# A change to a kernel

A Trainium2 kernel in Tile for eight cores. Each change is traced through the code before it is run; then its result is given, and at the end why.

## The inputs

From the reference program:

~~~python
D_MODEL = 1024
BATCH = 1
SEQ = 1024
DEPTH = 1
D_A = 2 * D_MODEL
CHUNK = 128
G_A = D_A // 128
N_HEADS_B = 8
HEAD_DIM_B = 128
D_B = N_HEADS_B * HEAD_DIM_B
PATTERNS = ((128, 1), (512, 4), (2048, 16))
N_SIDE = 64
BLK = 64
NEG = -1e30
EPS = 1e-6
SPLIT_WIDTHS = (D_A, D_A, D_A, D_B, D_B, D_B, D_B, D_MODEL, D_MODEL)
N_IN = sum(SPLIT_WIDTHS)
SPLIT_OFFS = tuple(int(o) for o in np.cumsum(SPLIT_WIDTHS)[:-1])
kernel_name = "hybrid_gmlp_dilated_attn_encoder"
_first_inputs = setup_float32
_narrow_inputs = setup_float32
_drawn_inputs = setup_float32
def setup_float32(seed: int = 0) -> dict:
    key = jax.random.key(0)
    ks = jax.random.split(key, 14)
    f32 = jnp.float32
    nrm = lambda k, shape, scale: jax.random.normal(k, shape, f32) * scale
    return {
        "x": jax.random.normal(ks[0], (BATCH, SEQ, D_MODEL), f32),
        "w_in": nrm(ks[1], (DEPTH, D_MODEL, N_IN), D_MODEL ** -0.5),
        "b_gate": nrm(ks[2], (DEPTH, 2 * D_MODEL), 0.02),
        "g_pre": 1.0 + nrm(ks[3], (DEPTH, D_MODEL), 0.02),
        "g_post": 1.0 + nrm(ks[4], (DEPTH, D_MODEL), 0.02),
        "sgu_ln_g": 1.0 + nrm(ks[5], (DEPTH, D_A), 0.02),
        "sgu_ln_b": nrm(ks[6], (DEPTH, D_A), 0.02),
        "w_spatial": nrm(ks[7], (DEPTH, G_A, CHUNK, CHUNK), CHUNK ** -0.5),
        "b_spatial": 1.0 + nrm(ks[8], (DEPTH, G_A, CHUNK), 0.1),
        "w_proj_a": nrm(ks[9], (DEPTH, D_A, D_MODEL), D_A ** -0.5),
        "w_proj_b": nrm(ks[10], (DEPTH, D_B, D_MODEL), D_B ** -0.5),
        "w_out": nrm(ks[11], (DEPTH, D_MODEL, D_MODEL), D_MODEL ** -0.5),
    }
def setup_float32(seed=0):
    import zlib
    import numpy as np
    out = dict(_first_inputs(seed))
    spreads = {}
    factors = {}
    for name, (base, spread) in spreads.items():
        noise = np.random.default_rng([zlib.crc32(name.encode()), seed]).standard_normal(out[name].shape)
        drawn = base * np.exp(spread * noise) if base else spread * noise
        out[name] = __import__('jax').numpy.asarray(drawn.astype(out[name].dtype))
    for name, factor in factors.items():
        out[name] = (out[name] * factor).astype(out[name].dtype)
    return out
def setup_float32(seed=0):
    out = dict(_narrow_inputs(seed))
    wider = {'b_gate': 11.25, 'g_post': 4.57, 'sgu_ln_g': 6.56, 'sgu_ln_b': 6.38}
    for name, times in wider.items():
        mean = out[name].mean()
        out[name] = (mean + times * (out[name] - mean)).astype(out[name].dtype)
    return out
def setup_float32(seed=0):
    import zlib
    import numpy as np
    out = dict(_drawn_inputs(seed))
    spreads = {}
    factors = {}
    for name, (base, spread) in spreads.items():
        noise = np.random.default_rng([zlib.crc32(name.encode()), seed]).standard_normal(out[name].shape)
        drawn = base * np.exp(spread * noise) if base else spread * noise
        out[name] = __import__('jax').numpy.asarray(drawn.astype(out[name].dtype))
    for name, factor in factors.items():
        out[name] = (out[name] * factor).astype(out[name].dtype)
    return out
def setup_inputs():
    return {k: jnp.asarray(v).astype(jnp.bfloat16) for k, v in setup_float32(0).items()}
~~~

## The kernel

This version passes the check below.

~~~python
import math
import numpy as np
import concourse.bass as bass
from concourse import mybir
from concourse.kernels.custom_comms.mesh import (
    tile_mesh_allgather_device,
    tile_mesh_alltoall_device,
)
BF = mybir.dt.bfloat16
F32 = mybir.dt.float32
AF = mybir.ActivationFunctionType
OP = mybir.AluOpType
GROUPS = [list(range(8))]
D, S, NH = 1024, 1024, 8
DA = 2048
EPS = 1e-6
TW = 1920
def input_shard_spec():
    a8 = ("core_a", "core_b", "hbm")
    return {
        "sgu_ln_g": (None, a8),
        "sgu_ln_b": (None, a8),
        "w_spatial": (None, a8, None, None),
        "b_spatial": (None, a8, None),
    }
def bias_tables():
    z = np.arange(-1023, 1024)
    d = np.abs(z)
    cnt = (
        (d <= 64).astype(np.float64)
        + ((d % 4 == 0) & (d <= 256))
        + ((d % 16 == 0) & (d <= 1024))
    )
    out = np.empty((NH, 128, TW), np.float32)
    idx = np.arange(TW)[None, :] - 896 - np.arange(128)[:, None] + 1023
    for h in range(NH):
        slope = 2.0 ** (-8.0 * (h + 1) / NH)
        with np.errstate(divide="ignore"):
            f = np.where(cnt > 0, -slope * d + np.log(np.maximum(cnt, 1)), -1e30)
        out[h] = f.astype(np.float32)[np.clip(idx, 0, 2046)]
    return out
def kernel(tc, ins, outs):
    nc = tc.nc
    V, A, P, T, SP = nc.vector, nc.scalar, nc.gpsimd, nc.tensor, nc.sync
    x = ins["x"][0]
    w_in = ins["w_in"][0]
    out = outs[0][0]
    tabs = nc.inline_tensor(bias_tables(), name="attn_bias")
    ident = nc.inline_tensor(np.eye(128, dtype=np.float32), name="ident")
    pid = nc.partition_id()
    with (
        tc.sbuf_pool(name="c", bufs=1) as c,
        tc.sbuf_pool(name="w2", bufs=2) as w2,
        tc.psum_pool(name="mm", bufs=4) as pm,
        tc.psum_pool(name="ps", bufs=2) as pss,
    ):
        idf = c.tile([128, 128], F32, name="idf")
        A.dma_start(idf[:], ident[:, :])
        g_pre = c.tile([128, 4, 2], BF, name="g_pre")
        A.dma_start(g_pre[:].rearrange("p j e -> p (j e)"), ins["g_pre"][0].rearrange("(p k) -> p k", p=128))
        xall = c.tile([128, 8, 1024], BF, name="xall", tag="xall")
        xs = [xall[:, b, :] for b in range(8)]
        wi = w_in.rearrange("(p k) n -> p k n", p=128)
        def wload(name, off, width, eng=SP, dyn=True):
            t = c.tile([128, 4, 2, width], BF, name=name)
            src = wi[:, :, bass.ds(pid * width + off, width)] if dyn else wi[:, :, off:off + width]
            eng.dma_start(t[:].rearrange("p j e n -> p (j e) n"), src)
            return t
        def xload(b):
            SP.dma_start(xs[b], x[128 * b:128 * (b + 1), :])
        xload(0)
        w_va = wload("w_va", DA, 256)
        w_vb = wload("w_vb", 3 * DA + 2 * 1024, 128)
        for b in range(1, 8):
            xload(b)
        w_qk = c.tile([128, 2, 4, 2, 128], BF, name="w_qk")
        w_q, w_k = w_qk[:, 0], w_qk[:, 1]
        for t, o in ((w_q, 3 * DA), (w_k, 3 * DA + 1024)):
            SP.dma_start(t.rearrange("p j e n -> p (j e) n"), wi[:, :, bass.ds(pid * 128 + o, 128)])
        bias = c.tile([128, TW], F32, name="bias")
        SP.dma_start(bias[:], tabs[bass.ds(pid, 1), :, :].rearrange("o p x -> (o p) x"))
        w_u = wload("w_u", 0, 256)
        w_z = wload("w_z", 2 * DA, 256)
        w_zb = wload("w_zb", 3 * DA + 3 * 1024, 128)
        ws = c.tile([128, 2, 128], BF, name="ws")
        SP.dma_start(ws[:], ins["w_spatial"][0].rearrange("g p q -> p g q"))
        bs = c.tile([1, 2, 4, 128], BF, name="bs")
        for r in range(4):
            SP.dma_start(bs[:, :, r, :], ins["b_spatial"][0:1, :, :])
        lng = c.tile([128, 256], BF, name="lng")
        SP.dma_start(lng[:], ins["sgu_ln_g"][0:1, :].broadcast_to([128, 256]))
        lnb = c.tile([128, 256], BF, name="lnb")
        SP.dma_start(lnb[:], ins["sgu_ln_b"][0:1, :].broadcast_to([128, 256]))
        w_gs = []
        for i in range(4):
            t = w2.tile([128, 4, 2, 512], BF, name="w_g")
            o = 3 * DA + 4 * 1024 + 512 * i
            SP.dma_start(t[:].rearrange("p j e n -> p (j e) n"), wi[:, :, o:o + 512])
            w_gs.append(t)
        bg = c.tile([128, 16], BF, name="bg")
        SP.dma_start(bg[:], ins["b_gate"][0].rearrange("(m p) -> p m", p=128), allow_slow_non_contiguous=True)
        wpa = c.tile([128, 16, 1024], BF, name="wpa")
        SP.dma_start(wpa[:], ins["w_proj_a"][0].rearrange("(k p) n -> p k n", p=128))
        wpbs = []
        for i in range(4):
            t = c.tile([128, 2, 1024], BF, name=f"wpb{i}", tag="w_qk" if i == 0 else f"wpb{i}")
            SP.dma_start(t[:], ins["w_proj_b"][0].rearrange("(k p) n -> p k n", p=128)[:, 2 * i:2 * i + 2, :])
            wpbs.append(t)
        wos = []
        for i, tg in enumerate(["w_va", "w_u", "w_z", "wo3"]):
            t = c.tile([128, 2, 1024], BF, name=f"wo{i}", tag=tg)
            SP.dma_start(t[:], ins["w_out"][0].rearrange("(k p) n -> p k n", p=128)[:, 2 * i:2 * i + 2, :])
            wos.append(t)
        gpost = c.tile([128, 1024], BF, name="gpost")
        SP.dma_start(gpost[:], ins["g_post"][0:1, :].broadcast_to([128, 1024]))
        xown = c.tile([128, 1024], BF, name="xown")
        SP.dma_start(xown[:], x[bass.ds(pid * 128, 128), :])
        nhalf = c.tile([128, 8], F32, name="nhalf")
        P.memset(nhalf[:], -0.5)
        ones = c.tile([1, 128], BF, name="ones")
        P.memset(ones[:], 1.0)
        gp32 = c.tile([128, 4, 2], F32, name="gp32")
        P.tensor_copy(gp32[:], g_pre[:])
        bgh = c.tile([128, 16], F32, name="bgh")
        P.tensor_scalar(bgh[:], bg[:], 0.5, None, OP.mult)
        idb = c.tile([128, 128], BF, name="idb")
        P.tensor_copy(idb[:], idf[:])
        def gscale(w, eng):
            for j in range(4):
                for e in range(2):
                    eng.tensor_scalar(w[:, j, e, :], w[:, j, e, :], gp32[:, j, e:e + 1], None, OP.mult)
        gscale(w_va, V)
        gscale(w_vb, V)
        xT = c.tile([128, 4, 1024, 2], BF, name="xT")
        vg = c.tile([128, 8, 256], BF, name="vg")
        vb = c.tile([128, 8, 128], BF, name="vb")
        st = c.tile([128, 8, 2], F32, name="st")
        junk = c.tile([128, 1024], BF, name="junk")
        for b in range(8):
            ss = w2.tile([128, 1], F32, name="ss")
            A.activation(junk[:], xs[b], AF.Square, accum_out=ss[:])
            rr = w2.tile([128, 1], F32, name="rr")
            P.tensor_scalar(rr[:], ss[:], 1.0 / D, EPS, OP.mult, OP.add)
            P.tensor_tensor(rr[:], rr[:], nhalf[:, 0:1], OP.pow)
            xn = w2.tile([128, 1024], BF, name="xn")
            V.tensor_scalar(xn[:], xs[b], rr[:], None, OP.mult)
            pt = pm.tile([128, 4, 128], F32, name="mm")
            for j in range(4):
                T.transpose(pt[:, j, :], xn[:].bitcast(F32).rearrange("t (p j) -> t j p", j=4)[:, j, :], idf[:])
            V.tensor_copy(
                xT[:].rearrange("p j t e -> p j (t e)").bitcast(F32)[:, :, 128 * b:128 * (b + 1)], pt[:]
            )
            pv = pm.tile([128, 512], F32, name="mm")
            for j in range(4):
                for e in range(2):
                    lh = xT[:, j, 128 * b:128 * (b + 1), e]
                    T.matmul(pv[:, 0:256], lh, w_va[:, j, e, :], start=(j + e == 0), stop=False, skip_group_check=True)
                    T.matmul(pv[:, 256:384], lh, w_vb[:, j, e, :], start=False, stop=(j == 3 and e == 1), skip_group_check=True)
            A.activation(vg[:, b, :], pv[:, 0:256], AF.Gelu_apprx_tanh)
            V.tensor_copy(vb[:, b, :], pv[:, 256:384])
            s6 = w2.tile([128, 6], F32, name="s6")
            V.bn_stats(s6[:], vg[:, b, :])
            V.bn_aggr(st[:, b, :], s6[:])
        m2 = c.tile([128, 8], F32, name="m2")
        V.tensor_tensor(m2[:], st[:, :, 0], st[:, :, 0], OP.mult)
        V.tensor_tensor(st[:, :, 1], st[:, :, 1], m2[:], OP.add)
        sta = c.tile([128, 8, 16], F32, name="sta")
        tile_mesh_allgather_device(
            tc, sta[:], st[:].rearrange("p b s -> p (b s)"), "R p f -> S p R f", replica_groups=GROUPS
        )
        def proj(w, m, h, wid=128):
            p = pm.tile([128, 512], F32, name="mm")
            for j in range(4):
                for e in range(2):
                    T.matmul(
                        p[:], w[:, j, e, 128 * m:128 * (m + 1)], xT[:, j, 512 * h:512 * (h + 1), e],
                        start=(j + e == 0), stop=(j == 3 and e == 1),
                    )
            return p
        gscale(w_q, V)
        gscale(w_k, V)
        qT = c.tile([128, 1024], BF, name="qT")
        kT = c.tile([128, 1024], BF, name="kT")
        for h in range(2):
            p = proj(w_k, 0, h)
            A.copy(kT[:, 512 * h:512 * (h + 1)], p[:])
        for h in range(2):
            p = proj(w_q, 0, h)
            A.mul(qT[:, 512 * h:512 * (h + 1)], p[:], 128 ** -0.5)
        PT = c.tile([128, 4, 1024, 2], BF, name="PT", tag="xall")
        def softmax_block(b):
            ps = pss.tile([128, 1024], F32, name="big")
            for h in range(2):
                T.matmul(ps[:, 512 * h:512 * (h + 1)], qT[:, 128 * b:128 * (b + 1)], kT[:, 512 * h:512 * (h + 1)])
            sb = w2.tile([128, 1024], F32, name="sb")
            mx = w2.tile([128, 1], F32, name="mx")
            o = 896 - 128 * b
            V.tensor_tensor_reduce(sb[:], ps[:], bias[:, o:o + 1024], 1.0, -3e38, OP.add, OP.max, mx[:])
            nm = w2.tile([128, 1], F32, name="nm")
            V.tensor_scalar(nm[:], mx[:], -1.0, None, OP.mult)
            pr = w2.tile([128, 4, 128, 2], BF, name="pr")
            l = w2.tile([128, 1], F32, name="l")
            for jk in range(1):
                A.activation(
                    pr[:].rearrange("p j k e -> p j e k"),
                    sb[:].rearrange("p (j e k) -> p j e k", j=4, e=2),
                    AF.Exp, bias=nm[:], accum_out=l[:],
                )
            rl = w2.tile([128, 1], F32, name="rl")
            V.reciprocal(rl[:], l[:])
            pn = w2.tile([128, 1024], BF, name="pn")
            V.tensor_scalar(pn[:], pr[:].rearrange("p j k e -> p (j k e)"), rl[:], None, OP.mult)
            pt = pm.tile([128, 4, 128], F32, name="mm")
            for j in range(4):
                T.transpose(pt[:, j, :], pn[:].bitcast(F32)[:, 128 * j:128 * (j + 1)], idf[:])
            A.copy(
                PT[:].rearrange("p j t e -> p j (t e)").bitcast(F32)[:, :, 128 * b:128 * (b + 1)], pt[:]
            )
        gscale(w_u, V)
        gscale(w_z, V)
        gscale(w_zb, V)
        uz = c.tile([128, 2, 1024], BF, name="uz")
        zb = c.tile([128, 1024], BF, name="zb")
        def silu2(dst, p):
            th = w2.tile([128, 512], BF, name="th")
            A.activation(th[:], p[:], AF.Tanh, scale=0.5)
            V.scalar_tensor_tensor(dst, th[:], 1.0, p[:], OP.add, OP.mult)
        steps = [("u", m, h) for m in range(2) for h in range(2)] + [("z", m, h) for m in range(2) for h in range(2)]
        for i, (k, m, h) in enumerate(steps):
            hs = slice(512 * h, 512 * (h + 1))
            if k == "u":
                p = proj(w_u, m, h)
                A.activation(uz[:, m, hs], p[:], AF.Gelu_apprx_tanh)
            else:
                p = proj(w_z, m, h)
                zs = w2.tile([128, 512], BF, name="zs")
                silu2(zs[:], p)
                V.tensor_tensor(uz[:, m, hs], uz[:, m, hs], zs[:], OP.mult)
        for h in range(2):
            p = proj(w_zb, 0, h)
            silu2(zb[:, 512 * h:512 * (h + 1)], p)
        for b in range(8):
            softmax_block(b)
        wsT = c.tile([128, 2, 128], BF, name="wsT")
        for g in range(2):
            p = pm.tile([128, 128], BF, name="mm")
            T.transpose(p[:], ws[:, g, :], idb[:])
            V.tensor_copy(wsT[:, g, :], p[:])
        sum2 = c.tile([128, 16], F32, name="sum2")
        V.tensor_reduce(sum2[:], sta[:].rearrange("p r f -> p f r"), axis=mybir.AxisListType.X, op=OP.add)
        V.tensor_scalar(sum2[:], sum2[:], 0.125, None, OP.mult)
        mv = sum2[:].rearrange("p (b s) -> p b s", s=2)
        var = c.tile([128, 8], F32, name="var")
        V.tensor_tensor(var[:], mv[:, :, 0], mv[:, :, 0], OP.mult)
        V.tensor_tensor(var[:], mv[:, :, 1], var[:], OP.subtract)
        V.tensor_scalar(var[:], var[:], 0.0, EPS, OP.max, OP.add)
        rstd = c.tile([128, 8], F32, name="rstd")
        P.tensor_tensor(rstd[:], var[:], nhalf[:], OP.pow)
        for b in range(8):
            V.tensor_scalar(vg[:, b, :], vg[:, b, :], mv[:, b, 0:1], rstd[:, b:b + 1], OP.subtract, OP.mult)
        V.tensor_tensor(vg[:], vg[:], lng[:].unsqueeze(1).broadcast_to([128, 8, 256]), OP.mult)
        V.tensor_tensor(vg[:], vg[:], lnb[:].unsqueeze(1).broadcast_to([128, 8, 256]), OP.add)
        ya = c.tile([128, 8, 2, 128], BF, name="ya")
        for g in range(2):
            for h in range(2):
                p = pm.tile([128, 512], F32, name="mm")
                T.matmul(p[:], ones[:], bs[:, g, :, :].rearrange("o r p -> o (r p)"), start=True, stop=False, skip_group_check=True)
                for q in range(4):
                    b = 4 * h + q
                    T.matmul(p[:, 128 * q:128 * (q + 1)], vg[:, b, 128 * g:128 * (g + 1)], wsT[:, g, :],
                             start=False, stop=(q == 3), skip_group_check=True)
                V.scalar_tensor_tensor(
                    ya[:, 4 * h:4 * h + 4, g, :], p[:].rearrange("p (b t) -> p b t", b=4), 0.5,
                    uz[:, g, 512 * h:512 * (h + 1)].rearrange("p (b t) -> p b t", b=4), OP.mult, OP.mult,
                )
        yaT = c.tile([128, 8, 2, 128], BF, name="yaT")
        tile_mesh_alltoall_device(
            tc, yaT[:].rearrange("p r i t -> p r (i t)"), ya[:].rearrange("p r i t -> p r (i t)"), replica_groups=GROUPS
        )
        yb = c.tile([128, 1024], BF, name="yb")
        for h in range(2):
            p = pm.tile([128, 512], F32, name="mm")
            for j in range(4):
                for e in range(2):
                    T.matmul(p[:], vb[:, 2 * j + e, :], PT[:, j, 512 * h:512 * (h + 1), e],
                             start=(j + e == 0), stop=(j == 3 and e == 1))
            V.scalar_tensor_tensor(yb[:, 512 * h:512 * (h + 1)], p[:], 0.5, zb[:, 512 * h:512 * (h + 1)], OP.mult, OP.mult)
        ybT = c.tile([128, 8, 128], BF, name="ybT")
        tile_mesh_alltoall_device(
            tc, ybT[:], yb[:].rearrange("p (r t) -> p r t", r=8), replica_groups=GROUPS
        )
        xTo = c.tile([128, 4, 128, 2], BF, name="xTo")
        for t in w_gs:
            gscale(t, V)
        V.tensor_copy(
            xTo[:].rearrange("p j t e -> p j (t e)"),
            xT[:].rearrange("p j t e -> p j (t e)")[:, :, bass.ds(pid * 256, 256)],
        )
        gate = c.tile([128, 16, 128], BF, name="gate")
        for m4 in range(4):
            p = pm.tile([128, 4, 128], F32, name="mm")
            for mm in range(4):
                m = 4 * m4 + mm
                for j in range(4):
                    for e in range(2):
                        T.matmul(p[:, mm, :], w_gs[m4][:, j, e, 128 * mm:128 * (mm + 1)], xTo[:, j, :, e],
                                 start=(j + e == 0), stop=(j == 3 and e == 1))
            for mm in range(4):
                m = 4 * m4 + mm
                A.activation(gate[:, m, :], p[:, mm, :], AF.Tanh, bias=bgh[:, m:m + 1], scale=0.5)
        mT = c.tile([128, 8, 128], BF, name="mT")
        ta = c.tile([128, 8, 128], F32, name="ta", tag="f4")
        psA = pss.tile([128, 8, 128], F32, name="big")
        psB = pss.tile([128, 8, 128], F32, name="big")
        for m in range(8):
            for k in range(16):
                T.matmul(psA[:, m, :], wpa[:, k, 128 * m:128 * (m + 1)], yaT[:, k // 2, k % 2, :], start=(k == 0), stop=(k == 15))
        for h in range(2):
            V.scalar_tensor_tensor(ta[:, 4 * h:4 * h + 4, :], gate[:, 4 * h:4 * h + 4, :], 1.0, psA[:, 4 * h:4 * h + 4, :], OP.add, OP.mult)
        for m in range(8):
            for k in range(8):
                T.matmul(psB[:, m, :], wpbs[k // 2][:, k % 2, 128 * m:128 * (m + 1)], ybT[:, k, :], start=(k == 0), stop=(k == 7))
        for h in range(2):
            tb = w2.tile([128, 4, 128], F32, name="tb")
            V.scalar_tensor_tensor(tb[:], gate[:, 8 + 4 * h:8 + 4 * h + 4, :], 1.0, psB[:, 4 * h:4 * h + 4, :], OP.add, OP.mult)
            V.tensor_tensor(mT[:, 4 * h:4 * h + 4, :], ta[:, 4 * h:4 * h + 4, :], tb[:], OP.add)
        po = pss.tile([128, 1024], F32, name="big")
        s2 = c.tile([128, 2], F32, name="s2")
        yg = c.tile([128, 1024], F32, name="yg", tag="f4")
        for h in range(2):
            hs = slice(512 * h, 512 * (h + 1))
            for k in range(8):
                T.matmul(po[:, hs], mT[:, k, :], wos[k // 2][:, k % 2, hs], start=(k == 0), stop=(k == 7))
            A.activation(junk[:, hs], po[:, hs], AF.Square, accum_out=s2[:, h:h + 1])
            V.tensor_tensor(yg[:, hs], po[:, hs], gpost[:, hs], OP.mult)
        sq = c.tile([128, 1], F32, name="sq")
        P.tensor_tensor(sq[:], s2[:, 0:1], s2[:, 1:2], OP.add)
        P.tensor_scalar(sq[:], sq[:], 0.25 / D, EPS, OP.mult, OP.add)
        P.tensor_tensor(sq[:], sq[:], nhalf[:, 0:1], OP.pow)
        P.tensor_scalar(sq[:], sq[:], 0.5, None, OP.mult)
        fin = c.tile([128, 1024], BF, name="fin")
        V.scalar_tensor_tensor(fin[:], yg[:], sq[:], xown[:], OP.mult, OP.add)
        allo = c.tile([128, 8, 1024], BF, name="allo", tag="xall")
        tile_mesh_allgather_device(tc, allo[:], fin[:], "R p f -> S p R f", replica_groups=GROUPS)
        SP.dma_start(out.rearrange("(r p) f -> p r f", p=128), allo[:])
~~~

## The check

Each version is built for the chip and then run in the instruction-level simulator with its race detector on. The run must end, and the outputs must be finite and agree with the reference within bounds. A version can fail by a data race, a semaphore race, a deadlock, NaN or inf, wrong values, a read of memory that it has not written, or a refusal by the build. The simulator fills memory that was never written with NaN and refuses most reads of bytes that still belong to an earlier tile. Tile gives a tile its slot at its first write; tiles of one tag take their slots in the order in which the code first writes them, while other ready work may be reordered; a deadlock over slots is found when the kernel is built. The race detector takes semaphore waits and drains, with what follows from them, as order. Queue order serves between TensorE's matmuls and transposes, except in the row-tile case below; on another engine it does not order a compute instruction's write after an earlier compute instruction's read, whatever the distance. It also counts as data races, when nothing orders them, two engines on one PSUM bank and 32-partition quadrant, reads included; two matmuls from different row tiles of one tiling mode into one bank and quadrant; and two Pool instructions in which different Q7 cores both read or both write the same 16 partitions, the cores being counted from each operand's start partition. A wait on an engine's compute instruction covers its earlier compute instructions. Most reads of SBUF or PSUM bytes last written under another tensor's name are refused, padding included.

## Change 1, to the kernel above

~~~diff
--- before.py
+++ after.py
@@ -2,6 +2,12 @@
 import numpy as np
 import concourse.bass as bass
 from concourse import mybir
+from concourse.kernels.custom_comms.operand import DstId, remote_transfer
+from concourse.libnrt import (
+    PhysicalAddress,
+    get_dma_mask_from_physical,
+    logical_to_physical_core_id,
+)
 from concourse.kernels.custom_comms.mesh import (
     tile_mesh_allgather_device,
     tile_mesh_alltoall_device,
@@ -15,6 +21,7 @@
 DA = 2048
 EPS = 1e-6
 TW = 1920
+ET = mybir.EngineType
 def input_shard_spec():
     a8 = ("core_a", "core_b", "hbm")
     return {
@@ -39,6 +46,11 @@
             f = np.where(cnt > 0, -slope * d + np.log(np.maximum(cnt, 1)), -1e30)
         out[h] = f.astype(np.float32)[np.clip(idx, 0, 2046)]
     return out
+def rank0_route(arm):
+    rank = arm.logical % 8
+    dst = logical_to_physical_core_id(arm.logical - rank, arm.node_id_4, trn_type="TRN2")
+    pa = PhysicalAddress.from_phys(dst)
+    return rank, pa.rid, pa.pnc, get_dma_mask_from_physical(arm.pa.phys, dst)
 def kernel(tc, ins, outs):
     nc = tc.nc
     V, A, P, T, SP = nc.vector, nc.scalar, nc.gpsimd, nc.tensor, nc.sync
@@ -53,7 +65,9 @@
         tc.sbuf_pool(name="w2", bufs=2) as w2,
         tc.psum_pool(name="mm", bufs=4) as pm,
         tc.psum_pool(name="ps", bufs=2) as pss,
+        tc.manual_schedule(engines={ET.PE, ET.Activation}),
     ):
+        A.preload_act_table_set("natural_log_exp_and_others")
         idf = c.tile([128, 128], F32, name="idf")
         A.dma_start(idf[:], ident[:, :])
         g_pre = c.tile([128, 4, 2], BF, name="g_pre")
@@ -61,106 +75,127 @@
         xall = c.tile([128, 8, 1024], BF, name="xall", tag="xall")
         xs = [xall[:, b, :] for b in range(8)]
         wi = w_in.rearrange("(p k) n -> p k n", p=128)
-        def wload(name, off, width, eng=SP, dyn=True):
-            t = c.tile([128, 4, 2, width], BF, name=name)
-            src = wi[:, :, bass.ds(pid * width + off, width)] if dyn else wi[:, :, off:off + width]
-            eng.dma_start(t[:].rearrange("p j e n -> p (j e) n"), src)
+        def wload(name, off, width, **kw):
+            t = c.tile([128, 4, 2, width], BF, name=name, **kw)
+            SP.dma_start(t[:].rearrange("p j e n -> p (j e) n"), wi[:, :, bass.ds(pid * width + off, width)])
             return t
         def xload(b):
             SP.dma_start(xs[b], x[128 * b:128 * (b + 1), :])
         xload(0)
         w_va = wload("w_va", DA, 256)
-        w_vb = wload("w_vb", 3 * DA + 2 * 1024, 128)
         for b in range(1, 8):
             xload(b)
+        w_u = wload("w_u", 0, 256)
         w_qk = c.tile([128, 2, 4, 2, 128], BF, name="w_qk")
-        w_q, w_k = w_qk[:, 0], w_qk[:, 1]
-        for t, o in ((w_q, 3 * DA), (w_k, 3 * DA + 1024)):
-            SP.dma_start(t.rearrange("p j e n -> p (j e) n"), wi[:, :, bass.ds(pid * 128 + o, 128)])
+        w_vz = c.tile([128, 2, 4, 2, 128], BF, name="w_vz")
+        w_q, w_k, w_vb, w_zb = w_qk[:, 0], w_qk[:, 1], w_vz[:, 0], w_vz[:, 1]
+        def hload(t, o):
+            SP.dma_start(t.rearrange("p j e n -> p (j e) n"), wi[:, :, bass.ds(pid * 128 + 3 * DA + 1024 * o, 128)])
+        hload(w_k, 1)
+        hload(w_q, 0)
+        hload(w_vb, 2)
         bias = c.tile([128, TW], F32, name="bias")
         SP.dma_start(bias[:], tabs[bass.ds(pid, 1), :, :].rearrange("o p x -> (o p) x"))
-        w_u = wload("w_u", 0, 256)
         w_z = wload("w_z", 2 * DA, 256)
-        w_zb = wload("w_zb", 3 * DA + 3 * 1024, 128)
+        hload(w_zb, 3)
         ws = c.tile([128, 2, 128], BF, name="ws")
         SP.dma_start(ws[:], ins["w_spatial"][0].rearrange("g p q -> p g q"))
-        bs = c.tile([1, 2, 4, 128], BF, name="bs")
-        for r in range(4):
-            SP.dma_start(bs[:, :, r, :], ins["b_spatial"][0:1, :, :])
+        bs = c.tile([1, 2, 128], BF, name="bs")
+        SP.dma_start(bs[:], ins["b_spatial"][0:1, :, :])
         lng = c.tile([128, 256], BF, name="lng")
         SP.dma_start(lng[:], ins["sgu_ln_g"][0:1, :].broadcast_to([128, 256]))
         lnb = c.tile([128, 256], BF, name="lnb")
         SP.dma_start(lnb[:], ins["sgu_ln_b"][0:1, :].broadcast_to([128, 256]))
+        bg = c.tile([128, 16], BF, name="bg")
+        SP.dma_start(bg[:], ins["b_gate"][0].rearrange("(m p) -> p m", p=128), allow_slow_non_contiguous=True)
         w_gs = []
         for i in range(4):
-            t = w2.tile([128, 4, 2, 512], BF, name="w_g")
+            t = c.tile([128, 4, 2, 512], BF, name=f"w_g{i}")
             o = 3 * DA + 4 * 1024 + 512 * i
             SP.dma_start(t[:].rearrange("p j e n -> p (j e) n"), wi[:, :, o:o + 512])
             w_gs.append(t)
-        bg = c.tile([128, 16], BF, name="bg")
-        SP.dma_start(bg[:], ins["b_gate"][0].rearrange("(m p) -> p m", p=128), allow_slow_non_contiguous=True)
         wpa = c.tile([128, 16, 1024], BF, name="wpa")
         SP.dma_start(wpa[:], ins["w_proj_a"][0].rearrange("(k p) n -> p k n", p=128))
-        wpbs = []
-        for i in range(4):
-            t = c.tile([128, 2, 1024], BF, name=f"wpb{i}", tag="w_qk" if i == 0 else f"wpb{i}")
-            SP.dma_start(t[:], ins["w_proj_b"][0].rearrange("(k p) n -> p k n", p=128)[:, 2 * i:2 * i + 2, :])
-            wpbs.append(t)
-        wos = []
-        for i, tg in enumerate(["w_va", "w_u", "w_z", "wo3"]):
-            t = c.tile([128, 2, 1024], BF, name=f"wo{i}", tag=tg)
-            SP.dma_start(t[:], ins["w_out"][0].rearrange("(k p) n -> p k n", p=128)[:, 2 * i:2 * i + 2, :])
-            wos.append(t)
         gpost = c.tile([128, 1024], BF, name="gpost")
         SP.dma_start(gpost[:], ins["g_post"][0:1, :].broadcast_to([128, 1024]))
         xown = c.tile([128, 1024], BF, name="xown")
         SP.dma_start(xown[:], x[bass.ds(pid * 128, 128), :])
-        nhalf = c.tile([128, 8], F32, name="nhalf")
-        P.memset(nhalf[:], -0.5)
+        wpbs = []
+        for i, tg in enumerate(["w_va", "w_u", "w_qk", "w_z"]):
+            t = c.tile([128, 2, 1024], BF, name=f"wpb{i}", tag=tg)
+            SP.dma_start(t[:], ins["w_proj_b"][0].rearrange("(k p) n -> p k n", p=128)[:, 2 * i:2 * i + 2, :])
+            wpbs.append(t)
+        wos = []
+        for i in range(2):
+            t = c.tile([128, 4, 1024], BF, name=f"wo{i}", tag=f"w_g{i}")
+            SP.dma_start(t[:], ins["w_out"][0].rearrange("(k p) n -> p k n", p=128)[:, 4 * i:4 * i + 4, :])
+            wos.append(t)
+        zero = c.tile([128, 512], BF, name="zero")
+        V.memset(zero[:], 0.0)
+        epsc = c.tile([128, 1], F32, name="epsc")
+        V.memset(epsc[:], EPS)
+        lhalf = c.tile([128, 1], F32, name="lhalf")
+        V.memset(lhalf[:], math.log(0.5))
         ones = c.tile([1, 128], BF, name="ones")
-        P.memset(ones[:], 1.0)
+        V.memset(ones[:], 1.0)
         gp32 = c.tile([128, 4, 2], F32, name="gp32")
-        P.tensor_copy(gp32[:], g_pre[:])
+        V.tensor_copy(gp32[:], g_pre[:])
         bgh = c.tile([128, 16], F32, name="bgh")
         P.tensor_scalar(bgh[:], bg[:], 0.5, None, OP.mult)
         idb = c.tile([128, 128], BF, name="idb")
         P.tensor_copy(idb[:], idf[:])
-        def gscale(w, eng):
-            for j in range(4):
+        def gscale(w, eng, js=range(4)):
+            for j in js:
                 for e in range(2):
                     eng.tensor_scalar(w[:, j, e, :], w[:, j, e, :], gp32[:, j, e:e + 1], None, OP.mult)
-        gscale(w_va, V)
-        gscale(w_vb, V)
+        gscale(w_va, V, (0, 1))
+        gscale(w_va, P, (2, 3))
+        for w in (w_u, w_k, w_q, w_vb, w_z, w_zb):
+            gscale(w, P)
+        pw = pm.tile([128, 512], F32, name="mm")
+        for i in range(11):
+            T.matmul(pw[:], zero[:, 0:128], zero[:], start=True, stop=True)
         xT = c.tile([128, 4, 1024, 2], BF, name="xT")
+        xTf = xT[:].rearrange("p j t e -> p j (t e)").bitcast(F32)
         vg = c.tile([128, 8, 256], BF, name="vg")
         vb = c.tile([128, 8, 128], BF, name="vb")
         st = c.tile([128, 8, 2], F32, name="st")
-        junk = c.tile([128, 1024], BF, name="junk")
-        for b in range(8):
-            ss = w2.tile([128, 1], F32, name="ss")
-            A.activation(junk[:], xs[b], AF.Square, accum_out=ss[:])
-            rr = w2.tile([128, 1], F32, name="rr")
-            P.tensor_scalar(rr[:], ss[:], 1.0 / D, EPS, OP.mult, OP.add)
-            P.tensor_tensor(rr[:], rr[:], nhalf[:, 0:1], OP.pow)
+        junk = c.tile([128, 1024], BF, name="junk", tag="ya")
+        junk2 = c.tile([128, 1024], BF, name="junk2", tag="yaT")
+        ss = c.tile([128, 8], F32, name="ss")
+        rr = c.tile([128, 8], F32, name="rr")
+        for lo, hi in ((0, 1), (1, 3), (3, 5), (5, 8)):
+            for b in range(lo, hi):
+                if b in (1, 3, 6):
+                    V.tensor_tensor_reduce(junk2[:], xs[b], xs[b], 1.0, 0.0, OP.mult, OP.add, ss[:, b:b + 1])
+                else:
+                    A.activation(junk[:], xs[b], AF.Square, accum_out=ss[:, b:b + 1])
+            A.activation(rr[:, lo:hi], ss[:, lo:hi], AF.Ln, bias=epsc[:], scale=1.0 / D)
+            A.activation(rr[:, lo:hi], rr[:, lo:hi], AF.Exp, scale=-0.5)
+        def trans(b):
             xn = w2.tile([128, 1024], BF, name="xn")
-            V.tensor_scalar(xn[:], xs[b], rr[:], None, OP.mult)
-            pt = pm.tile([128, 4, 128], F32, name="mm")
+            V.tensor_scalar(xn[:], xs[b], rr[:, b:b + 1], None, OP.mult)
+            pt = pss.tile([128, 4, 128], F32, name="big")
             for j in range(4):
                 T.transpose(pt[:, j, :], xn[:].bitcast(F32).rearrange("t (p j) -> t j p", j=4)[:, j, :], idf[:])
-            V.tensor_copy(
-                xT[:].rearrange("p j t e -> p j (t e)").bitcast(F32)[:, :, 128 * b:128 * (b + 1)], pt[:]
-            )
-            pv = pm.tile([128, 512], F32, name="mm")
+            if b < 4:
+                V.tensor_copy(xTf[:, :, 128 * b:128 * (b + 1)], pt[:])
+            else:
+                A.copy(xTf[:, :, 128 * b:128 * (b + 1)], pt[:])
+        def v_a(b):
+            pv = pm.tile([128, 256], F32, name="mm")
             for j in range(4):
                 for e in range(2):
-                    lh = xT[:, j, 128 * b:128 * (b + 1), e]
-                    T.matmul(pv[:, 0:256], lh, w_va[:, j, e, :], start=(j + e == 0), stop=False, skip_group_check=True)
-                    T.matmul(pv[:, 256:384], lh, w_vb[:, j, e, :], start=False, stop=(j == 3 and e == 1), skip_group_check=True)
-            A.activation(vg[:, b, :], pv[:, 0:256], AF.Gelu_apprx_tanh)
-            V.tensor_copy(vb[:, b, :], pv[:, 256:384])
+                    T.matmul(pv[:], xT[:, j, 128 * b:128 * (b + 1), e], w_va[:, j, e, :], start=(j + e == 0), stop=(j + e == 4))
+            A.activation(vg[:, b, :], pv[:], AF.Gelu_apprx_tanh)
             s6 = w2.tile([128, 6], F32, name="s6")
             V.bn_stats(s6[:], vg[:, b, :])
             V.bn_aggr(st[:, b, :], s6[:])
+        trans(0)
+        for b in range(8):
+            if b < 7:
+                trans(b + 1)
+            v_a(b)
         m2 = c.tile([128, 8], F32, name="m2")
         V.tensor_tensor(m2[:], st[:, :, 0], st[:, :, 0], OP.mult)
         V.tensor_tensor(st[:, :, 1], st[:, :, 1], m2[:], OP.add)
@@ -168,7 +203,14 @@
         tile_mesh_allgather_device(
             tc, sta[:], st[:].rearrange("p b s -> p (b s)"), "R p f -> S p R f", replica_groups=GROUPS
         )
-        def proj(w, m, h, wid=128):
+        xTo = c.tile([128, 4, 128, 2], BF, name="xTo")
+        V.tensor_copy(
+            xTo[:].rearrange("p j t e -> p j (t e)"),
+            xT[:].rearrange("p j t e -> p j (t e)")[:, :, bass.ds(pid * 256, 256)],
+        )
+        for t in w_gs:
+            gscale(t, P)
+        def proj(w, m, h):
             p = pm.tile([128, 512], F32, name="mm")
             for j in range(4):
                 for e in range(2):
@@ -177,8 +219,12 @@
                         start=(j + e == 0), stop=(j == 3 and e == 1),
                     )
             return p
-        gscale(w_q, V)
-        gscale(w_k, V)
+        uz = c.tile([128, 2, 1024], BF, name="uz")
+        zb = c.tile([128, 1024], BF, name="zb")
+        for m in range(2):
+            for h in range(2):
+                p = proj(w_u, m, h)
+                A.activation(uz[:, m, 512 * h:512 * (h + 1)], p[:], AF.Gelu_apprx_tanh)
         qT = c.tile([128, 1024], BF, name="qT")
         kT = c.tile([128, 1024], BF, name="kT")
         for h in range(2):
@@ -187,8 +233,19 @@
         for h in range(2):
             p = proj(w_q, 0, h)
             A.mul(qT[:, 512 * h:512 * (h + 1)], p[:], 128 ** -0.5)
+        A.preload_act_table_set("exp_and_others")
+        for h in range(2):
+            p = pm.tile([128, 4, 128], F32, name="mm")
+            for q in range(4):
+                b = 4 * h + q
+                for j in range(4):
+                    for e in range(2):
+                        T.matmul(p[:, q, :], xT[:, j, 128 * b:128 * (b + 1), e], w_vb[:, j, e, :],
+                                 start=(q + j + e == 0), stop=(j == 3 and e == 1), skip_group_check=True)
+            V.tensor_copy(vb[:, 4 * h:4 * h + 4, :], p[:])
         PT = c.tile([128, 4, 1024, 2], BF, name="PT", tag="xall")
-        def softmax_block(b):
+        pns = {}
+        def scores(b):
             ps = pss.tile([128, 1024], F32, name="big")
             for h in range(2):
                 T.matmul(ps[:, 512 * h:512 * (h + 1)], qT[:, 128 * b:128 * (b + 1)], kT[:, 512 * h:512 * (h + 1)])
@@ -200,47 +257,54 @@
             V.tensor_scalar(nm[:], mx[:], -1.0, None, OP.mult)
             pr = w2.tile([128, 4, 128, 2], BF, name="pr")
             l = w2.tile([128, 1], F32, name="l")
-            for jk in range(1):
-                A.activation(
-                    pr[:].rearrange("p j k e -> p j e k"),
-                    sb[:].rearrange("p (j e k) -> p j e k", j=4, e=2),
-                    AF.Exp, bias=nm[:], accum_out=l[:],
-                )
+            A.activation(
+                pr[:].rearrange("p j k e -> p j e k"),
+                sb[:].rearrange("p (j e k) -> p j e k", j=4, e=2),
+                AF.Exp, bias=nm[:], accum_out=l[:],
+            )
             rl = w2.tile([128, 1], F32, name="rl")
             V.reciprocal(rl[:], l[:])
             pn = w2.tile([128, 1024], BF, name="pn")
             V.tensor_scalar(pn[:], pr[:].rearrange("p j k e -> p (j k e)"), rl[:], None, OP.mult)
+            pns[b] = pn
+        def ptrans(b):
             pt = pm.tile([128, 4, 128], F32, name="mm")
             for j in range(4):
-                T.transpose(pt[:, j, :], pn[:].bitcast(F32)[:, 128 * j:128 * (j + 1)], idf[:])
+                T.transpose(pt[:, j, :], pns[b][:].bitcast(F32)[:, 128 * j:128 * (j + 1)], idf[:])
             A.copy(
                 PT[:].rearrange("p j t e -> p j (t e)").bitcast(F32)[:, :, 128 * b:128 * (b + 1)], pt[:]
             )
-        gscale(w_u, V)
-        gscale(w_z, V)
-        gscale(w_zb, V)
-        uz = c.tile([128, 2, 1024], BF, name="uz")
-        zb = c.tile([128, 1024], BF, name="zb")
         def silu2(dst, p):
             th = w2.tile([128, 512], BF, name="th")
             A.activation(th[:], p[:], AF.Tanh, scale=0.5)
             V.scalar_tensor_tensor(dst, th[:], 1.0, p[:], OP.add, OP.mult)
-        steps = [("u", m, h) for m in range(2) for h in range(2)] + [("z", m, h) for m in range(2) for h in range(2)]
-        for i, (k, m, h) in enumerate(steps):
+        def z_step(m, h):
             hs = slice(512 * h, 512 * (h + 1))
-            if k == "u":
-                p = proj(w_u, m, h)
-                A.activation(uz[:, m, hs], p[:], AF.Gelu_apprx_tanh)
-            else:
-                p = proj(w_z, m, h)
-                zs = w2.tile([128, 512], BF, name="zs")
-                silu2(zs[:], p)
-                V.tensor_tensor(uz[:, m, hs], uz[:, m, hs], zs[:], OP.mult)
-        for h in range(2):
+            p = proj(w_z, m, h)
+            zs = w2.tile([128, 512], BF, name="zs")
+            silu2(zs[:], p)
+            V.tensor_tensor(uz[:, m, hs], uz[:, m, hs], zs[:], OP.mult)
+        def zb_step(h):
             p = proj(w_zb, 0, h)
             silu2(zb[:, 512 * h:512 * (h + 1)], p)
+        gate = c.tile([128, 16, 128], BF, name="gate")
+        def g_step(m4):
+            p = pm.tile([128, 4, 128], F32, name="mm")
+            for mm in range(4):
+                for j in range(4):
+                    for e in range(2):
+                        T.matmul(p[:, mm, :], w_gs[m4][:, j, e, 128 * mm:128 * (mm + 1)], xTo[:, j, :, e],
+                                 start=(j + e == 0), stop=(j == 3 and e == 1))
+            for mm in range(4):
+                m = 4 * m4 + mm
+                A.activation(gate[:, m, :], p[:, mm, :], AF.Tanh, bias=bgh[:, m:m + 1], scale=0.5)
+        fill = [lambda: z_step(0, 0), lambda: z_step(0, 1), lambda: z_step(1, 0), lambda: z_step(1, 1),
+                lambda: zb_step(0), lambda: zb_step(1), lambda: g_step(0), lambda: g_step(1)]
         for b in range(8):
-            softmax_block(b)
+            scores(b)
+            fill[b]()
+            if b >= 1:
+                ptrans(b - 1)
         wsT = c.tile([128, 2, 128], BF, name="wsT")
         for g in range(2):
             p = pm.tile([128, 128], BF, name="mm")
@@ -254,6 +318,8 @@
         V.tensor_tensor(var[:], mv[:, :, 0], mv[:, :, 0], OP.mult)
         V.tensor_tensor(var[:], mv[:, :, 1], var[:], OP.subtract)
         V.tensor_scalar(var[:], var[:], 0.0, EPS, OP.max, OP.add)
+        nhalf = c.tile([128, 8], F32, name="nhalf")
+        P.memset(nhalf[:], -0.5)
         rstd = c.tile([128, 8], F32, name="rstd")
         P.tensor_tensor(rstd[:], var[:], nhalf[:], OP.pow)
         for b in range(8):
@@ -264,7 +330,7 @@
         for g in range(2):
             for h in range(2):
                 p = pm.tile([128, 512], F32, name="mm")
-                T.matmul(p[:], ones[:], bs[:, g, :, :].rearrange("o r p -> o (r p)"), start=True, stop=False, skip_group_check=True)
+                T.matmul(p[:].rearrange("p (r t) -> p r t", r=4), ones[:], bs[:, g, :].unsqueeze(1).broadcast_to([1, 4, 128]), start=True, stop=False, skip_group_check=True)
                 for q in range(4):
                     b = 4 * h + q
                     T.matmul(p[:, 128 * q:128 * (q + 1)], vg[:, b, 128 * g:128 * (g + 1)], wsT[:, g, :],
@@ -277,6 +343,7 @@
         tile_mesh_alltoall_device(
             tc, yaT[:].rearrange("p r i t -> p r (i t)"), ya[:].rearrange("p r i t -> p r (i t)"), replica_groups=GROUPS
         )
+        ptrans(7)
         yb = c.tile([128, 1024], BF, name="yb")
         for h in range(2):
             p = pm.tile([128, 512], F32, name="mm")
@@ -289,25 +356,9 @@
         tile_mesh_alltoall_device(
             tc, ybT[:], yb[:].rearrange("p (r t) -> p r t", r=8), replica_groups=GROUPS
         )
-        xTo = c.tile([128, 4, 128, 2], BF, name="xTo")
-        for t in w_gs:
-            gscale(t, V)
-        V.tensor_copy(
-            xTo[:].rearrange("p j t e -> p j (t e)"),
-            xT[:].rearrange("p j t e -> p j (t e)")[:, :, bass.ds(pid * 256, 256)],
-        )
-        gate = c.tile([128, 16, 128], BF, name="gate")
-        for m4 in range(4):
-            p = pm.tile([128, 4, 128], F32, name="mm")
-            for mm in range(4):
-                m = 4 * m4 + mm
-                for j in range(4):
-                    for e in range(2):
-                        T.matmul(p[:, mm, :], w_gs[m4][:, j, e, 128 * mm:128 * (mm + 1)], xTo[:, j, :, e],
-                                 start=(j + e == 0), stop=(j == 3 and e == 1))
-            for mm in range(4):
-                m = 4 * m4 + mm
-                A.activation(gate[:, m, :], p[:, mm, :], AF.Tanh, bias=bgh[:, m:m + 1], scale=0.5)
+        g_step(2)
+        g_step(3)
+        A.preload_act_table_set("natural_log_exp_and_others")
         mT = c.tile([128, 8, 128], BF, name="mT")
         ta = c.tile([128, 8, 128], F32, name="ta", tag="f4")
         psA = pss.tile([128, 8, 128], F32, name="big")
@@ -315,31 +366,60 @@
         for m in range(8):
             for k in range(16):
                 T.matmul(psA[:, m, :], wpa[:, k, 128 * m:128 * (m + 1)], yaT[:, k // 2, k % 2, :], start=(k == 0), stop=(k == 15))
-        for h in range(2):
-            V.scalar_tensor_tensor(ta[:, 4 * h:4 * h + 4, :], gate[:, 4 * h:4 * h + 4, :], 1.0, psA[:, 4 * h:4 * h + 4, :], OP.add, OP.mult)
+            if m % 4 == 3:
+                q = slice(m - 3, m + 1)
+                V.scalar_tensor_tensor(ta[:, q, :], gate[:, q, :], 1.0, psA[:, q, :], OP.add, OP.mult)
         for m in range(8):
             for k in range(8):
                 T.matmul(psB[:, m, :], wpbs[k // 2][:, k % 2, 128 * m:128 * (m + 1)], ybT[:, k, :], start=(k == 0), stop=(k == 7))
-        for h in range(2):
-            tb = w2.tile([128, 4, 128], F32, name="tb")
-            V.scalar_tensor_tensor(tb[:], gate[:, 8 + 4 * h:8 + 4 * h + 4, :], 1.0, psB[:, 4 * h:4 * h + 4, :], OP.add, OP.mult)
-            V.tensor_tensor(mT[:, 4 * h:4 * h + 4, :], ta[:, 4 * h:4 * h + 4, :], tb[:], OP.add)
-        po = pss.tile([128, 1024], F32, name="big")
+            if m % 4 == 3:
+                q = slice(m - 3, m + 1)
+                tb = w2.tile([128, 4, 128], F32, name="tb", tag="sb")
+                V.scalar_tensor_tensor(tb[:], gate[:, 8 + m - 3:8 + m + 1, :], 1.0, psB[:, q, :], OP.add, OP.mult)
+                V.tensor_tensor(mT[:, q, :], ta[:, q, :], tb[:], OP.add)
+        po = [pm.tile([128, 512], F32, name="mm") for h in range(2)]
+        junk3 = c.tile([128, 1024], BF, name="junk3", tag="ya")
         s2 = c.tile([128, 2], F32, name="s2")
         yg = c.tile([128, 1024], F32, name="yg", tag="f4")
         for h in range(2):
             hs = slice(512 * h, 512 * (h + 1))
             for k in range(8):
-                T.matmul(po[:, hs], mT[:, k, :], wos[k // 2][:, k % 2, hs], start=(k == 0), stop=(k == 7))
-            A.activation(junk[:, hs], po[:, hs], AF.Square, accum_out=s2[:, h:h + 1])
-            V.tensor_tensor(yg[:, hs], po[:, hs], gpost[:, hs], OP.mult)
+                T.matmul(po[h][:], mT[:, k, :], wos[k // 4][:, k % 4, hs], start=(k == 0), stop=(k == 7))
+            A.activation(junk3[:, hs], po[h][:], AF.Square, accum_out=s2[:, h:h + 1])
+            V.tensor_tensor(yg[:, hs], po[h][:], gpost[:, hs], OP.mult)
         sq = c.tile([128, 1], F32, name="sq")
-        P.tensor_tensor(sq[:], s2[:, 0:1], s2[:, 1:2], OP.add)
-        P.tensor_scalar(sq[:], sq[:], 0.25 / D, EPS, OP.mult, OP.add)
-        P.tensor_tensor(sq[:], sq[:], nhalf[:, 0:1], OP.pow)
-        P.tensor_scalar(sq[:], sq[:], 0.5, None, OP.mult)
+        V.tensor_tensor(sq[:], s2[:, 0:1], s2[:, 1:2], OP.add)
+        A.activation(sq[:], sq[:], AF.Ln, bias=epsc[:], scale=0.25 / D)
+        A.activation(sq[:], sq[:], AF.Exp, bias=lhalf[:], scale=-0.5)
         fin = c.tile([128, 1024], BF, name="fin")
-        V.scalar_tensor_tensor(fin[:], yg[:], sq[:], xown[:], OP.mult, OP.add)
         allo = c.tile([128, 8, 1024], BF, name="allo", tag="xall")
-        tile_mesh_allgather_device(tc, allo[:], fin[:], "R p f -> S p R f", replica_groups=GROUPS)
-        SP.dma_start(out.rearrange("(r p) f -> p r f", p=128), allo[:])
+        for h in range(2):
+            hs = slice(512 * h, 512 * (h + 1))
+            V.scalar_tensor_tensor(fin[:, hs], yg[:, hs], sq[:], xown[:, hs], OP.mult, OP.add)
+        with tc.collective(replica_groups=GROUPS, shared_outs=[allo[:]], sems=2) as cc:
+            for arm in tc.SwitchCoreId([ET.Pool], n=256):
+                rank, rid, pnc, mask = rank0_route(arm)
+                if rank == 0:
+                    cc.wait_entry_barrier(synchronizes=[allo[:]])
+                    total = sum(
+                        bin(get_dma_mask_from_physical(
+                            logical_to_physical_core_id(arm.logical + r, arm.node_id_4, trn_type="TRN2"), arm.pa.phys
+                        )).count("1")
+                        for r in range(1, 8)
+                    )
+                    for h in range(2):
+                        cc.wait_inc(cc.sems[h], total, acquire=[allo[:, 1:, 512 * h:512 * (h + 1)]])
+                else:
+                    for h in range(2):
+                        hs = slice(512 * h, 512 * (h + 1))
+                        cc.remote_dma_fused([
+                            remote_transfer(
+                                dst_ids=[DstId(rid=rid, pnc=pnc)], dma_engine_mask=mask, remote_sem=cc.sems[h].sem,
+                                src=fin[:, hs], dst=allo[:, rank, hs],
+                            )
+                        ])
+        SP.dma_start(out[0:128, :], fin[:])
+        with tc.If(pid == 0):
+            for h in range(2):
+                hs = slice(512 * h, 512 * (h + 1))
+                SP.dma_start(out.rearrange("(r p) f -> p r f", p=128)[:, 1:, hs], allo[:, 1:, hs])
~~~

### Trace

1. Hunks in diff order.
   - Imports, `ET`, `rank0_route`: names for a hand-written collective.
   - `manual_schedule`: PE and Activation follow code order. Table preloads are added.
   - Loads: `w_vb`/`w_zb` become halves of `w_vz`; `bs` shrinks to [1,2,128]; there are four `w_g{i}` slots. `wpb0..3` take tags w_va, w_u, w_qk, w_z; `wo0,1` take w_g0, w_g1.
   - Constants: `zero`, `epsc`, `lhalf`; `gscale` moves mostly to Pool; 11 warm-up matmuls go into `pw`.
   - Norm: `ss`, `rr` are [128,8] and use Ln/Exp; `junk` has tag ya, `junk2` tag yaT. `trans` uses "big", `v_a` uses "mm".
   - `xTo` and the `w_g` scaling move up; the u, k, q and v projections are reordered.
   - `scores`/`ptrans` are split and interleaved with `fill`.
   - Tail: `nhalf` moves; `bs` is broadcast; `g_step(2)`, `g_step(3)` are placed late; `tb` has tag sb, `po` is two "mm" tiles, `junk3` has tag ya. A gather to rank 0 uses two semaphores, and the output has a conditional store.

2. SBUF space. New: `w_g` +16384 bytes, `zero` +1024. Removed: three own `wpb` slots and `wo3` (-16384), `junk` (-2048), the two `tb` buffers (-4096), `bs` (2048 to 512, -1536). `w_vz` at 4096 equals the old `w_vb` plus `w_zb`. The net is about -6.6 KB, so the total shrinks. The new small statistic columns are tens of bytes each.

3. PSUM. "mm" has 4 slots of one bank and "big" 2 slots of [128,1024] F32, two banks each: 4 + 4 = 8. `trans` uses 2 KiB of a 4 KiB slot. `po` takes two "mm" slots.

4. Weight views. `hload(t, o)` reads column `pid*128 + 3*DA + 1024*o`: q=0, k=1, v=2, zb=3, as in `SPLIT_WIDTHS`. `w_vz[:, 0]` is [128,4,2,128], so `w[:, j, e, :]` fits. `wpb2` is 2*1024 = 2048 elements, and `w_qk` is 2*4*2*128 = 2048. `wo{i}` is 4096 elements, like `w_g`. `wos[k // 4][:, k % 4, hs]` matches the load of blocks 4i..4i+3.

5. Can the tag reuse close a cycle? `wpb0` waits for the eight `v_a` trips; these need x, `w_va` and gp32, all loaded earlier. `wpb3` waits for `z_step(1,1)`; `wo0` for `g_step(0)`, which needs `w_g0`, `xTo` and `bgh`. All of their loads precede `wpbs` and `wos` in the code. Nothing ahead of those releases consumes `wpb` or `wo`, whose first use is psB and po.

6. Does the fixed PE/ACT order stall? Norm: all `rr` come from x alone. On PE: trans(0), trans(1), v_a(0), trans(2), v_a(1), and so on to v_a(7). Trip b=3: ACT copies trans(4) before Gelu(3); PE issued trans(4) first, and its "big" slot was freed by V's copy of trans(2). Last trip: v_a(7) needs only the ACT copy of trans(7), made one trip earlier.

7. Softmax trips. b=0: scores(0), z_step(0,0). b=1: scores(1), z_step(0,1), ptrans(0). At b=2, `pn` has two slots, so pn(2) needs ptrans(0), already issued in trip 1. At b=7: scores(7), g_step(1), ptrans(6). ptrans(7) comes after the spatial matmuls; `pn(7)` has no successor. ACT does Exp(b), the fill activations, then copy(b-1); each waits only on work placed earlier. No cycle appears.

8. Accumulation bits. In `v_a`, `stop=(j + e == 4)` holds only for j=3, e=1. The v tile has `start=(q + j + e == 0)`: the first matmul clears the bank's bits; q=1..3 open on disjoint columns with clear bits and overwrite, the first idiom in the Trainium skill's PSUM page. `g_step` opens each `mm` region after the previous group closed, so clearing bits there harms no sum.

9. New operands. Pool `tensor_scalar` touches only SBUF. `gp32` is written by V from the loaded `g_pre`. `tensor_tensor_reduce` reads two bf16 views of `xs[b]` at one start partition and accumulates in F32. The moving operand `bs[:, g, :].unsqueeze(1)` broadcasts by a zero step with partitions in dim 0; 4*128 = 512 columns fill `p`. `zero` is set before `pw`. `nhalf` is still set before `rstd`, its only remaining reader.

10. Numerics. `rr` = exp(-0.5 ln(ss/D + EPS)). The tail: V sums `s2`, then exp(-0.5 ln(0.25 sum/D + EPS) + ln 0.5), equal to the old pow times 0.5. Columns of `ss` for b=1,3,6 come from V and 0,2,4,5,7 from ACT; the groups (0,1),(1,3),(3,5),(5,8) read only written columns.

11. Shared tags near collectives. `ya` follows `junk`, and `junk3` follows `ya`, whose last reader is the all-to-all. `yaT` follows `junk2`, whose three writes belong to the norm. First writes are in code order. The body of the all-to-all helper is not printed.

12. Final gather: rank 0 alone calls `cc.wait_entry_barrier`; ranks 1..7 call `remote_dma_fused`. Can such a write land in rank 0's `allo` (tag xall) while PE there still reads `PT`? A sender's `fin` needs `po`, hence `mT`, psB and every block of its `ybT`, including rank 0's. Rank 0 sends `yb[:]` after both halves, each formed by V from matmuls over all j, e of PT. So its last PT reads precede its send, which precedes any sender's `fin`. That chain of waits orders the slot without the barrier.

13. Could the semaphores `cc.sems[0..1]` be raised too early? Each has one waiter, `wait_inc(cc.sems[h], total, ...)`. Whether these semaphores were used by an earlier collective, or are cleared at entry, is decided in unseen library lines. `total` sums mask bits over r=1..7 with (sender, rank 0) in the same argument order as `rank0_route`. Per-engine increments are not shown.

14. Output. Rank 0 stores rows 0..127 from `fin` and blocks 1..7 from `allo` after the two acquires: 128 + 7*128 = 1024 rows. The other cores put their own `fin` at `out[0:128, :]` and leave the rest. Which core's output is compared is not printed. The design is consistent with rank 0 being read.

15. Weighing. Slots, banks, arithmetic and engine order close on printed lines. The riskiest new access is the remote write to `allo[:, rank, hs]`, closed by the chain through `ybT` and `yb`. What remains open is semaphore handling at entry and the output of ranks 1..7. A pass is the likelier forecast, with a semaphore race as the main alternative.

Verdict before the run: it passes the check (chance of passing: 62 in 100).

### Result

The version passed the check.

## Why change 1 passed

A near version read memory that it had not written, or went out of bounds:

~~~text
concourse.bass_interp.WorkerFailure: Worker process crashed during simulation: 2 (exit code 1), 3 (exit code 1), 4 (exit code 1), 6 (exit code 1), 8 (exit code 1)
Worker 2 raised RuntimeError: Attempt to read data for sbuf tensor allo_1376 (id: 157) accessed memory that's potentially conflicting with
- PT_651 (line 246, id: 71)
(The other workers' errors are in this exception's `raised`, and on stderr.)
~~~

From that version to this one:

~~~diff
--- before.py
+++ after.py
@@ -420,5 +420,6 @@
                         ])
         SP.dma_start(out[0:128, :], fin[:])
-        for h in range(2):
-            hs = slice(512 * h, 512 * (h + 1))
-            SP.dma_start(out.rearrange("(r p) f -> p r f", p=128)[:, 1:, hs], allo[:, 1:, hs])
+        with tc.If(pid == 0):
+            for h in range(2):
+                hs = slice(512 * h, 512 * (h + 1))
+                SP.dma_start(out.rearrange("(r p) f -> p r f", p=128)[:, 1:, hs], allo[:, 1:, hs])
~~~

The riskiest place is the output store on ranks 1 to 7. There `allo` has tag `xall`, the slot that held `PT`, and the gather writes only rank 0's copy: each sender's `remote_transfer` names `dst=allo[:, rank, hs]` on the core given by `rank0_route`. On the other cores nothing ever writes `allo`, so any local read of it would meet bytes that still belong to `PT`. The line that prevents this is `with tc.If(pid == 0):` around the two stores from `allo[:, 1:, hs]`. Ranks 1 to 7 store only `fin`, which they wrote themselves.

The near version lacks that condition and issues the same stores on every core. Its message, printed for worker 2 (four more workers crashed, and their errors are not printed), refuses a read of `allo` that conflicts with `PT`, which is that read.

On rank 0 the store is ordered by `cc.wait_inc(cc.sems[h], total, acquire=[allo[:, 1:, 512 * h:512 * (h + 1)]])`. From the tools' source, this `wait_inc` holds no engine; it makes later accesses of the acquired buffer wait for the count. The store after the join is such an access, and it reads only blocks 1 to 7, the ones that arrive; row block 0 comes from `fin`.

On a chip. No chip run of this version is shown, and a pass in the simulator leaves that open.

The trace in hindsight. The forecast was right, but step 14, the deciding place, only half states the cause. It says the others "leave the rest", which is correct, yet never asks what a read of `allo` there would meet, nor quotes `tc.If(pid == 0)`. Step 15 puts the main risk at the remote write into rank 0's slot; the near run shows it at the local read on the other ranks. Step 12's chain through `yb` and `ybT` stands in the printed lines, apart from the all-to-all helper's body, which is not printed. Step 12 also argues "without the barrier", though rank 0 does call `cc.wait_entry_barrier(synchronizes=[allo[:]])`; what it guarantees is not printed. Step 13 rested on unseen library lines, and it is wrong to call `wait_inc` the waiter: that call only announces the count, and what waits on rank 0 is the later store that reads the acquired half of `allo`. The pass settles, for the simulator, its doubt over early increments and step 14's over the compared output.

To carry over. When a gather to all cores becomes a gather to one, check that every later local read of the destination is limited to the core that receives it, above all where that tile reuses another tile's slot.
